# A change to a kernel

A Trainium2 kernel in Tile. Each change is traced through the code before it is run; then its result is given, and at the end why.

## The inputs

From the reference program:

~~~python
D_MODEL = 1024
BATCH = 1
SEQ = 2048
DEPTH = 1
DEC_BATCH = 1
DEC_SEQ = 32
PAST_LEN = 512
CHUNK = 64
D_MIX = D_MODEL
D_POOL = D_MIX // 2
D_HG = D_MIX - D_POOL
POOL_WINDOWS = (2, 4, 8, 16)
N_POOL_GROUPS = len(POOL_WINDOWS)
POOL_GROUP = D_POOL // N_POOL_GROUPS
POOL_HIST = max(POOL_WINDOWS) - 1
HG_HEAD_DIM = 128
HG_HEADS = D_HG // HG_HEAD_DIM
D_IN = D_POOL + 4 * D_HG
D_FF = -(-8 * D_MODEL // (3 * 256)) * 256
EPS = 1e-6
kernel_name = "hymba_pool_hgrn2_stream_step"
_drawn_inputs = setup_inputs
def setup_inputs(seed: int = 0) -> dict:
    key = jax.random.key(seed)
    ks = jax.random.split(key, 20)
    f32 = jnp.float32
    def nrm(k, shape, scale):
        return jax.random.normal(k, shape, f32) * scale
    return {
        "x_prompt": nrm(ks[0], (BATCH, SEQ, D_MODEL), 1.0),
        "x_sample": nrm(ks[1], (DEC_BATCH, DEC_SEQ, D_MODEL), 1.0),
        "cache_pool": nrm(ks[2], (DEPTH, DEC_BATCH, POOL_HIST, D_POOL), 1.0),
        "state_hgrn": nrm(ks[3], (DEPTH, DEC_BATCH, HG_HEADS, HG_HEAD_DIM, HG_HEAD_DIM), 0.5),
        "g_pre_mix": 1.0 + nrm(ks[4], (DEPTH, D_MODEL), 0.05),
        "w_in": nrm(ks[5], (DEPTH, D_MODEL, D_IN), D_MODEL ** -0.5),
        "w_pool": nrm(ks[6], (DEPTH, N_POOL_GROUPS, POOL_GROUP, POOL_GROUP), POOL_GROUP ** -0.5),
        "pool_scale": 1.0 + nrm(ks[7], (DEPTH, D_POOL), 0.05),
        "lb_logits": nrm(ks[8], (DEPTH + 1, D_HG), 0.5),
        "g_hg_norm": 1.0 + nrm(ks[9], (DEPTH, HG_HEAD_DIM), 0.05),
        "w_out": nrm(ks[10], (DEPTH, D_MIX, D_MODEL), D_MIX ** -0.5),
        "g_post_mix": 1.0 + nrm(ks[11], (DEPTH, D_MODEL), 0.05),
        "g_pre_ffn": 1.0 + nrm(ks[12], (DEPTH, D_MODEL), 0.05),
        "w_gate": nrm(ks[13], (DEPTH, D_MODEL, D_FF), D_MODEL ** -0.5),
        "w_up": nrm(ks[14], (DEPTH, D_MODEL, D_FF), D_MODEL ** -0.5),
        "w_down": nrm(ks[15], (DEPTH, D_FF, D_MODEL), D_FF ** -0.5),
        "g_post_ffn": 1.0 + nrm(ks[16], (DEPTH, D_MODEL), 0.05),
    }
def setup_inputs(seed=0):
    import zlib
    import numpy as np
    out = dict(_drawn_inputs(seed))
    spreads = {}
    factors = {}
    for name, (base, spread) in spreads.items():
        noise = np.random.default_rng([zlib.crc32(name.encode()), seed]).standard_normal(out[name].shape)
        drawn = base * np.exp(spread * noise) if base else spread * noise
        out[name] = __import__('jax').numpy.asarray(drawn.astype(out[name].dtype))
    for name, factor in factors.items():
        out[name] = (out[name] * factor).astype(out[name].dtype)
    return out
~~~

## The kernel

This version passes the check below. Parts that the changes do not touch are left out, as marked.

~~~python
from contextlib import ExitStack
import numpy as np
import concourse.bass as bass
import concourse.tile as tile
from concourse import mybir
F32 = mybir.dt.float32
F32R = mybir.dt.float32r
BF16 = mybir.dt.bfloat16
I32 = mybir.dt.int32
AF = mybir.ActivationFunctionType
ALU = mybir.AluOpType
PSUM = bass.MemoryType.PSUM
P = 128
D = 1024
KD = D // P
# ... lines 16 to 20 left out
NS = 32
# ... lines 22 to 24 left out
NU = 39
NT = 22
NSB = 4
STEP = 1900.0
LOOK = 1
LOOKRAW = 2
TMAX = HALF + NS
CHUNK = 128
NCH = HALF // CHUNK
C_ID = 0
C_MASK = P
NGRP = 6
C_RC = C_MASK + NGRP * 16
C_I4 = C_RC + 4 * 16
C_END = C_I4 + NS
# ... lines 40 to 46 stand in the diff
    s = np.arange(P) % 32
    t = np.arange(32)
    m = []
    ev, od = t[0::2], t[1::2]
    m.append(s[:, None] == ev[None, :])
    m.append((s[:, None] == od[None, :]) | (s[:, None] == od[None, :] - 1))
    for lev in (1, 2, 3, 4):
        h = 1 << lev
        tr = t[(t // h) % 2 == 1]
        m.append((s[:, None] // (2 * h) == tr[None, :] // (2 * h)) & ((s[:, None] // h) % 2 == 0))
    for i, mm in enumerate(m):
        c[:, C_MASK + 16 * i:C_MASK + 16 * (i + 1)] = mm.astype(np.float32)
    for g, w in enumerate(WINDOWS):
        c[:, C_RC + 16 * g:C_RC + 16 * (g + 1)] = 1.0 / np.minimum(np.arange(16) + 1, w).astype(np.float32)[None, :]
    c[:, C_I4:C_I4 + NS] = (s[:, None] == t[None, :]).astype(np.float32)
    return c
def body(tc, ins, outs, cst):
    nc = tc.nc
    ctx = ExitStack()
    with ctx:
# ... lines 67 to 69 left out
        SP = ctx.enter_context(tc.tile_pool(name="sp", bufs=2))
        MM = ctx.enter_context(tc.tile_pool(name="mm", bufs=4, space=PSUM))
# ... lines 72 to 75 left out
        def xtile(name, shape=None):
            return UP.tile(shape or [P, TMAX], F32R, tag="u", name=name)
        def mmbank(name="mmb"):
            return MM.tile([P, 512], F32, tag="mm", name=name)
        def axbank(name="axb"):
            return AX.tile([P, 512], F32, tag="ax", name=name)
        def small(name, shape, bufs=4, dt=F32):
            return SP.tile(shape, dt, tag=name, name=name, bufs=bufs)
        def t2(name, shape=None, dt=F32):
            return TP.tile(shape or [P, 512], dt, tag="t", name=name)
        cons = CP.tile([P, C_END], F32, name="cons")
        x_first = []
        rows = t2("rows", [32, P])
        nc.vector.memset(rows, 0.0)
        for i in range(2):
            xt = ztile("xt", [P, D])
            nc.sync.dma_start(out=xt, in_=ins["x_prompt"][0, i * P:(i + 1) * P, :])
            x_first.append((xt, P))
# ... lines 94 to 104 left out
        w_gate = ins["w_gate"][0]
        w_up = ins["w_up"][0]
        w_down = ins["w_down"][0]
        vec = CP.tile([P, 32], F32, name="vec")
        vps = axbank("vps")
        nc.tensor.transpose(vps[:, 0:32], rows, ident[0:32, 0:32])
        nc.vector.tensor_copy(vec, vps[:, 0:32])
        g_pre, g_ffn, p_scale, g_hg = vec[:, 0:8], vec[:, 8:16], vec[:, 16:20], vec[:, 28:29]
        lbt = CP.tile([P, 5, 4], F32, name="lbt")
        lb, oml = lbt[:, 3], lbt[:, 4]
        def gate_bounds():
            la, lz = vec[:, 20:24], vec[:, 24:28]
            nc.vector.tensor_tensor(lbt[:, 0], la, lz, ALU.max)
            nc.vector.tensor_tensor(lbt[:, 1], la, lbt[:, 0], ALU.subtract)
# ... lines 119 to 151 left out
        def mm(out, l, r, start, stop, ns, more=False):
            nc.tensor.matmul(out, l, r, start=start, stop=stop, skip_group_check=more)
            Pace.t += ns
        def rcost(n):
            return max(107.0, n / 2.4 + 2.5)
        class Task:
            def __init__(self, gen, delay=0.0, after=None):
                self.gen, self.ready, self.after, self.done = gen, Pace.t + delay, after, False
                Pace.tasks.append(self)
            def step(self):
                try:
                    self.ready = Pace.t + next(self.gen)
                except StopIteration:
                    self.done = True
                    Pace.tasks.remove(self)
            def finish(self):
                if self.after is not None and not self.after.done:
                    self.after.finish()
                while not self.done:
                    self.step()
# ... lines 172 to 177 left out
        def split(raw):
            hi, lo = [], []
# ... lines 180 to 187 left out
        def raw_cols(w, c0):
            raw = ztile("wraw", [P, KD * P])
            nc.sync.dma_start(out=raw.rearrange("p (k c) -> p k c", c=P), in_=w[:, c0:c0 + P].rearrange("(k p) c -> p k c", p=P))
            return raw
        def raw_rows2(w, k, c0):
            raw = ztile("wrow", [P, 2 * 512])
            nc.sync.dma_start(out=raw.rearrange("p (k c) -> p k c", c=512),
                              in_=w[k * P:(k + 2) * P, c0:c0 + 512].rearrange("(k p) c -> p k c", p=P))
            return raw
        def raw_down(j):
            raw = ztile("wdr", [P, D])
# ... lines 199 to 205 left out
        def want(fn):
            Stream.items.append(fn)
        def ahead(n):
            its = Stream.items
            while Stream.nraw < min(n + LOOKRAW, len(its)):
                its[Stream.nraw] = its[Stream.nraw]()
                Stream.nraw += 1
            while Stream.nsplit < min(n, len(its)):
# ... lines 214 to 223 left out
        def gemm_cols(w, act, n0, n1, ps):
            _, hi, lo = w
# ... lines 226 to 228 left out
            for k, (ah, al) in enumerate(act):
                wh, wl = (x[k // 4][:, (k % 4) * P:(k % 4 + 1) * P] for x in (hi, lo))
                for a, b in ((wh, ah), (wh, al), (wl, ah)):
                    mm(ps[:, 0:n], a, b[:, n0:n1], i == 0, i == cnt - 1, rcost(n))
                    i += 1
                poll()
        def sumsq(src, r, st):
            junk = SP.tile([P, D], BF16, tag="junk", name="junk", bufs=1)
            nc.scalar.activation(junk[0:r, 0:src.shape[1]], src, AF.Square, accum_out=st)
        def rstd_of(st, r, split2=False):
            if split2:
                nc.gpsimd.tensor_scalar(st[0:r, 2:3], st[0:r, 1:2], 1.0 / D, st[0:r, 2:3], ALU.mult, ALU.add)
            else:
                nc.gpsimd.tensor_scalar(st[0:r, 2:3], st[0:r, 0:1], 1.0 / D, EPS, ALU.mult, ALU.add)
# ... lines 243 to 247 left out
        def to_channels(tiles, dst, gcol, col0, seen=None, which=()):
            n = P * len(tiles)
            per = 512 // n
            for k0 in range(0, KD, per):
                ps = axbank("tps")
                for kk in range(per):
                    for i, xn in enumerate(tiles):
                        c = kk * n + i * P
                        nc.tensor.transpose(ps[:, c:c + P], xn[:, (k0 + kk) * P:(k0 + kk + 1) * P], ident)
                        tick(107)
                for kk in range(per):
                    k = k0 + kk
                    src = ps[:, kk * n:(kk + 1) * n]
                    hi, lo = dst[k]
                    nc.scalar.activation(hi[:, col0:col0 + n], src, AF.Copy, scale=gcol[:, k:k + 1])
                    nc.vector.scalar_tensor_tensor(lo[:, col0:col0 + n], src, gcol[:, k:k + 1],
                                                   hi[:, col0:col0 + n].bitcast(F32), ALU.mult, ALU.subtract)
                if seen is not None:
# ... lines 266 to 273 stand in the diff
                        c = kk * 256 + i * P
                        nc.tensor.transpose(ps[:, c:c + P], xn[:, (2 * kp + kk) * P:(2 * kp + kk + 1) * P], ident)
# ... lines 276 to 313 stand in the diff
            for k in range(KD):
                nc.tensor.transpose(ps[:, k * NS:(k + 1) * NS], xn[0:NS, k * P:(k + 1) * P], ident[0:NS, 0:NS])
                tick(60)
            nc.vector.tensor_tensor(raw, ps[:, 0:KD * NS].rearrange("p (k t) -> p k t", t=NS),
                                    gcol.unsqueeze(2).broadcast_to([P, KD, NS]), ALU.mult)
            for k in range(KD if dst else 0):
                hi, lo = dst[k]
                nc.scalar.copy(hi[:, HALF:TMAX], raw[:, k])
                nc.vector.tensor_tensor(lo[:, HALF:TMAX], raw[:, k], hi[:, HALF:TMAX].bitcast(F32), ALU.subtract)
        def sample_sum(dst, ps, nq):
            nc.scalar.copy(dst, ps[0:32, :])
            for q in range(1, nq):
                nc.vector.tensor_tensor(dst, ps[32 * q:32 * q + 32, :], dst, ALU.add)
        def sample_mm(ps, i, n, l, r):
            q = i % 4
            mm(ps[32 * q:32 * q + 32, :], l, r, i < 4, i >= n - 4, 215.0)
# ... lines 330 to 333 left out
        def make_half(B):
            S = Half()
            S.B = B
            S.T = TMAX if B else HALF
            S.tok0 = HALF if B else 0
            S.blocks = [(0, 352), (352, 704), (704, 1056)] if B else [(0, 512), (512, 1024)]
            return S
        def front_norm(S, tg):
            def channels():
                if S.hT is None:
                    S.hT = [(xtile(f"hThi{k}"), xtile(f"hTlo{k}")) for k in range(KD)]
                    if S.B:
                        S.hsr = SP.tile([P, KD, NS], F32, tag="hs", name="hsr", bufs=1)
                        S.ysr = SP.tile([P, KD, NS], F32, tag="ysr", name="ysr", bufs=1)
            early = not S.B and tg == 0
            xs = list(x_first) if early else []
            if early:
                ahead(0)
            for i in range(len(xs), 4):
                xt = ztile("xt", [P, D])
                r0 = S.tok0 + (tg * 4 + i) * P
                nc.sync.dma_start(out=xt, in_=x_p[r0:r0 + P, :])
                xs.append((xt, P))
            if S.B and tg == 1:
                xq = ztile("xts", [NS, D])
                nc.sync.dma_start(out=xq, in_=x_s)
                xs.append((xq, NS))
            yield 1000.0 if S.B else 0.0
            if early:
                channels()
                for a in (0, 2):
                    for xt, r in xs[a:a + 2]:
                        st = new_stat()
                        sumsq(xt, r, st[0:r, 0:1])
                        nc.vector.tensor_scalar(xt, xt, rstd_of(st, r), None, ALU.mult)
                    yield 2000.0
                    yield from to_channels([x for x, _ in xs[a:a + 2]], S.hT, g_pre, a * P, S.seen[tg], (a // 2,))
                return
            rs = []
            for xt, r in xs:
                st = new_stat()
                sumsq(xt, r, st[0:r, 0:1])
                rs.append(rstd_of(st, r))
            for (xt, r), q in zip(xs, rs):
                nc.vector.tensor_scalar(xt, xt, q, None, ALU.mult)
            xq = xs[4][0] if len(xs) > 4 else None
            xs = [x for x, _ in xs[:4]]
            yield 8000.0 if S.B else 6000.0
            channels()
            yield from to_channels(xs, S.hT, g_pre, tg * 512, S.seen[tg], (0, 1))
            if xq is not None:
# ... lines 385 to 398 left out
        def values(S, tg):
# ... lines 400 to 403 left out
            sps = axbank("vsps") if smp else None
            early = not S.B and tg == 0
# ... lines 406 to 409 left out
            for k, tiles in steps:
                if k not in ws:
                    ws[k] = take(1 if early else 2)
                raw, hi, lo = ws[k]
# ... lines 414 to 417 left out
                for kk in range(2):
                    ah, al = S.hT[k + kk]
                    cs = slice(kk * 512, kk * 512 + 512)
# ... lines 421 to 472 left out
        def put_y(S, k, cols, raw):
            hi, lo = S.y[k]
            nc.scalar.copy(hi[:, cols], raw)
            nc.vector.tensor_tensor(lo[:, cols], raw, hi[:, cols].bitcast(F32), ALU.subtract)
        def hgrn(S, H, h):
            B, T = S.B, S.T
# ... lines 479 to 487 left out
            def group(goff, src, pick, n=16):
                for c, j, out in blks:
                    c0 = c * P + 32 * j
# ... lines 491 to 494 left out
            def merge(m, tcur):
                nonlocal toff
                L = 1 << m
# ... lines 498 to 508 left out
            def masked(dst, bank, row0, col0, nch, r):
                bv = bank[row0:row0 + r, col0:col0 + 96 * nch].rearrange("p (c x) -> p c x", x=96)
                for i in range(NGRP):
                    mk = cons[row0:row0 + r, C_MASK + 16 * i:C_MASK + 16 * i + 16].bitcast(I32).unsqueeze(1).broadcast_to([r, nch, 16])
                    src = bv[:, :, 16 * i:16 * i + 16]
                    if i == 1 or i == 2:
                        src = bv[:, :, 16:48].rearrange("p c (b y) -> p c b y", y=4)[:, :, :, 2 * i - 2:2 * i]
# ... lines 516 to 522 left out
                    else:
                        L = 1 << (i - 1)
                        o = dst.rearrange("p c (a two l) -> p c a two l", two=2, l=L)[:, :, :, 1, :]
                        mk = mk.rearrange("p c (a l) -> p c a l", l=L)
                        src = src.rearrange("p c (a l) -> p c a l", l=L)
# ... lines 528 to 546 left out
            for c in range(NCH):
                o = 384 + (c % 4) * 32
                for j in (0, 2):
                    c0 = c * P + 32 * j
# ... lines 551 to 591 left out
            for sb in range(2):
                kps = axbank("kps")
                for c in range(4):
                    c0 = (sb * 4 + c) * P
# ... lines 596 to 635 left out
            if B:
# ... lines 637 to 649 left out
                s1 = small("S0", [P, P], bufs=2)
# ... lines 651 to 670 left out
        def pool_window(S, g, e_t, es):
# ... lines 672 to 690 left out
            else:
                nc.vector.tensor_copy(es[:, 0:HIST], shist[:, g, 0:HIST])
                s1, s2 = small("es1", [P, 48], bufs=2), small("es2", [P, 48], bufs=2)
                S.ds[g] = s2 if w in (2, 8) else s1
                window(es, NS, (s1, s2), S.ds[g], False)
        def pool_mix(S, g, e_t, es):
            S.y[g] = (ztile("yhi", dt=F32R), ztile("ylo", dt=F32R))
            d_t = S.d[g]
            for sbk in range(2):
                ps = axbank("pps")
                mm(ps, wpool[:, g, :], d_t[:, sbk * 512:(sbk + 1) * 512], True, True, 858.0)
                hi, lo = S.y[g]
# ... lines 703 to 720 left out
        def project(S, tg):
            tcB[0] = S.B
            smp = S.B and tg == 1
            yms = [ztile("ym", [P, D]) for _ in range(4)]
            yss = ztile("yms", [NS, D]) if smp else None
            sts = [new_stat() for _ in range(5 if smp else 4)]
            for dh in range(2):
                ds = slice(dh * 512, dh * 512 + 512)
                pss = [mmbank("ops") for _ in range(3)] + [axbank("ops")]
                sps = axbank("osps") if smp else None
                for ki in range(0, KD, 2):
                    k = KORDER[ki]
                    raw, hi, lo = take(2)
                    if k == 6:
                        S.hgrn.finish()
                    elif k == 2:
                        S.pools[2].finish()
                    elif k == 0:
                        S.pools[0].finish()
                    for kk in range(2):
                        ah, al = S.y[k + kk]
                        cs = slice(kk * 512, kk * 512 + 512)
                        for i in range(4):
                            ts = slice((tg * 4 + i) * P, (tg * 4 + i + 1) * P)
                            for n, (a, b) in enumerate(((ah, hi[kk]), (ah, lo[kk]), (al, hi[kk]))):
                                mm(pss[i], a[:, ts], b, ki + kk == 0 and n == 0, ki + kk == KD - 1 and n == 2, rcost(512))
                            poll()
                        if smp:
                            sample_mm(sps, ki + kk, KD, S.ysr[:, k + kk, :], raw[:, cs])
                if dh == 0 and tg == 1:
                    S.post[0].finish()
                for i in range(4):
                    nc.vector.tensor_tensor(yms[i][:, ds], pss[i], S.gpm[:, ds], ALU.mult)
                    sumsq(pss[i], P, sts[i][:, dh:dh + 1])
                if smp:
                    sample_sum(yss[:, ds], sps, 4)
                    sumsq(yss[:, ds], NS, sts[4][0:NS, dh:dh + 1])
                    nc.gpsimd.tensor_tensor(yss[:, ds], yss[:, ds], S.gpm[0:NS, ds], ALU.mult)
                if dh == 0:
                    for i in range(5 if smp else 4):
                        r = P if i < 4 else NS
                        nc.gpsimd.tensor_scalar(sts[i][0:r, 2:3], sts[i][0:r, 0:1], 1.0 / D, EPS, ALU.mult, ALU.add)
            S.post.append(Task(post(S, tg, yms, yss, sts), 0.0, after=S.post[-1] if S.post else None))
        def post(S, tg, yms, yss, sts):
            if tg == 0:
                S.F = {}
                if S.B:
                    S.hs2 = SP.tile([P, KD, NS], F32, tag="hs", name="hs2", bufs=1)
            its = []
            for i in range(5 if yss is not None else 4):
                ym, r = (yms[i], P) if i < 4 else (yss, NS)
                r0 = S.tok0 + (tg * 4 + i) * P if i < 4 else SEQ
                xsrc = x_p[r0:r0 + P, :] if i < 4 else x_s
                its.append((ym, r, r0, xsrc, sts[i], rstd_of(sts[i], r, True)))
            yield 600.0
            def stat2(ym, r):
                s2 = new_stat()
                sumsq(ym, r, s2[0:r, 0:1])
                return rstd_of(s2, r)
            def scaled(it, q, act):
# ... lines 781 to 783 left out
                else:
                    nc.vector.tensor_scalar(ym, ym, q, None, ALU.mult)
            def x_halves(r, xsrc):
                xh = [t2("xr") for _ in range(2)]
                for i in range(2):
                    nc.sync.dma_start(out=xh[i][0:r], in_=xsrc[:, i * 512:(i + 1) * 512])
                return xh
            q = [None] * len(its)
            for n, (ym, r, r0, xsrc, st, rs) in enumerate(its):
                xh = x_halves(r, xsrc)
                for i in range(2):
                    ds = slice(i * 512, (i + 1) * 512)
                    nc.vector.scalar_tensor_tensor(ym[:, ds], ym[:, ds], rs, xh[i][0:r], ALU.mult, ALU.add)
                nc.sync.dma_start(out=x1d[r0:r0 + r, :], in_=ym)
                if n >= 1:
                    q[n - 1] = stat2(*its[n - 1][:2])
                if n == 3:
                    scaled(its[0], q[0], False)
                yield 2100.0
            last = len(its) - 1
            q[last] = stat2(*its[last][:2])
# ... lines 805 to 827 stand in the diff
                    out += [(m - 1, 4), (m - 1, 3)]
                out += [(m, 6), (m, 2), (m, 7), (m, 5)]
            return out + [(n - 1, 4), (n - 1, 3)]
        def hidden(S, pair, blk):
# ... lines 832 to 850 stand in the diff
            yield 2500.0
            zps = axbank("zps")
            for c in range(4):
                mm(zps[:, c * NS:(c + 1) * NS], st[:, c * P:(c + 1) * P], cons[:, C_I4:C_I4 + NS], True, True, 215.0)
            sg = small("sgs", [P, 2 * NS], bufs=2)
            nc.scalar.activation(sg, zps[:, 0:2 * NS], AF.Silu)
            nc.vector.tensor_tensor(S.hsm[:, 2 * pair:2 * pair + 2, :].rearrange("p j t -> p (j t)"),
                                    zps[:, 2 * NS:4 * NS], sg, ALU.mult)
# ... lines 859 to 896 stand in the diff
                    wh, wl = wf[:, 0, kk * P:(kk + 1) * P], wf[:, 1, kk * P:(kk + 1) * P]
# ... lines 898 to 909 stand in the diff
                    M.gate = mats[m - 1] if m % 2 else None
                    M.x = mmbank("gx")
# ... lines 912 to 974 stand in the diff
                nc.sync.dma_start(out=xh[i][0:r], in_=x1d[row0:row0 + r, i * 512:(i + 1) * 512])
            return xh
        def finish(fs, r, row0, out, st):
            xh = residual(row0, r)
            rs = rstd_of(st, r, True)
            for i in range(2):
                ds = slice(i * 512, i * 512 + 512)
                nc.vector.scalar_tensor_tensor(fs[i][0:r], fs[i][0:r], rs, xh[i][0:r], ALU.mult, ALU.add)
                nc.sync.dma_start(out=out[:, ds], in_=fs[i][0:r])
        class Down:
            w = [None] * len(GROUPS)
        def down_load(g):
            W = Down.w[g] = Half()
            W.np = len(GROUPS[g])
            W.r = [(raw_down(2 * p), raw_down(2 * p + 1)) for p in GROUPS[g]]
            W.t1, W.t2, W.t3, W.f = [None] * W.np, [None] * W.np, [None] * W.np, {}
        def down_form(g, p):
            W = Down.w[g]
            hi, lo = xtile("dhi", [P, W.np * 512]), xtile("dlo", [P, W.np * 512])
            for i, (r1, r2) in enumerate(W.r):
                b11, b12, b21, b22 = r1[:, 0:512], r1[:, 512:1024], r2[:, 0:512], r2[:, 512:1024]
                if p == 6:
                    W.t1[i], W.t2[i] = t2("t1"), t2("t2")
                    nc.gpsimd.tensor_tensor(W.t1[i], b12, b11, ALU.subtract)
                    nc.gpsimd.tensor_tensor(W.t2[i], b22, W.t1[i], ALU.subtract)
                elif p == 7:
                    W.t3[i] = t2("t3")
                    nc.gpsimd.tensor_tensor(W.t3[i], b22, b12, ALU.subtract)
                elif p == 4:
                    nc.gpsimd.tensor_tensor(W.t2[i], b21, W.t2[i], ALU.subtract)
                src = {1: b11, 2: b21, 3: b22, 4: W.t2[i], 5: W.t1[i], 6: W.t2[i], 7: W.t3[i]}[p]
                cs = slice(i * 512, (i + 1) * 512)
                nc.scalar.copy(hi[:, cs], src)
                nc.vector.tensor_tensor(lo[:, cs], src, hi[:, cs].bitcast(F32), ALU.subtract)
            W.f[p] = (hi, lo)
# ... lines 1010 to 1014 left out
        def down(halves):
            units = [(g, S, tp) for g in range(len(GROUPS)) for S in halves for tp in range(4)]
            U = [Half() for _ in units]
            acc = {}
            sacc = [axbank("sacc") for _ in range(2)]
# ... lines 1020 to 1022 left out
            def fetch(n, p):
                if n < len(units):
                    g, S, tp = units[n]
                    W = Down.w[g]
                    tl = t2("hst", [P, len(GROUPS[g]), 2, P], F32R)
                    nc.sync.dma_start(out=tl.bitcast(F32), in_=S.hd[g][p - 1, tp])
                    U[n].h[p] = tl
            def product(n, p, ps, start):
                g = units[n][0]
                W, h = Down.w[g], U[n].h.pop(p)
                hi, lo = W.f[p]
                for i in range(W.np):
                    cs = slice(i * 512, (i + 1) * 512)
                    ah, al, wh, wl = h[:, i, 0, :], h[:, i, 1, :], hi[:, cs], lo[:, cs]
                    for k, (a, b) in enumerate(((ah, wh), (ah, wl), (al, wh))):
                        mm(ps, a, b, start and i == 0 and k == 0, i == W.np - 1 and k == 2, rcost(512), not start)
                    poll()
            def plus(n, dst, ps):
# ... lines 1041 to 1049 stand in the diff
                f = acc[t][:, dh * 512:dh * 512 + 512]
                if t not in stats:
                    stats[t] = [new_stat(), 0, {}]
                st, _, fs = stats[t]
                sumsq(f, P, st[:, dh:dh + 1])
                if dh == 0:
                    nc.gpsimd.tensor_scalar(st[:, 2:3], st[:, 0:1], 1.0 / D, EPS, ALU.mult, ALU.add)
                fg = fs[dh] = t2("fg")
                (nc.vector if n == len(units) - 1 else nc.gpsimd).tensor_tensor(fg, f, gpf[0][:, dh * 512:dh * 512 + 512], ALU.mult)
                stats[t][1] += 1
                if stats[t][1] == 2:
                    finish(fs, P, t * P, outs[0][0, t * P:(t + 1) * P, :], st)
            def step(n, p):
                g, S, tp = units[n]
                last = g == len(GROUPS) - 1
                u = U[n]
                t = (8 if S.B else 0) + tp
                if p == 1:
                    for q in (t, t + 4):
                        if q not in acc:
                            acc[q] = ztile("acc", [P, D])
                    u.x = mmbank("dx")
                    product(n, 1, u.x, True)
                    plus(n, acc[t][:, 0:512], u.x)
                elif p == 2:
                    z = mmbank("dz")
                    product(n, 2, z, True)
                    add(acc[t][:, 0:512], z)
                    if last:
                        half_done(n, t, 0)
                elif p == 6:
                    product(n, 6, u.x, False)
                    plus(n, acc[t + 4][:, 0:512], u.x)
                elif p == 7:
                    u.y = axbank("dy")
                    product(n, 7, u.y, True)
                elif p == 5:
                    product(n, 5, u.x, False)
                    plus(n, acc[t + 4][:, 512:1024], u.x)
                    add(acc[t + 4][:, 512:1024], u.y)
                    if last:
                        half_done(n, t + 4, 1)
                elif p == 4:
                    product(n, 4, u.y, False)
                    add(acc[t + 4][:, 0:512], u.y)
                    if last:
                        half_done(n, t + 4, 0)
                else:
                    product(n, 3, u.x, False)
                    if g == 0:
                        nc.scalar.copy(acc[t][:, 512:1024], u.x)
                    else:
                        add(acc[t][:, 512:1024], u.x)
                    if last:
                        half_done(n, t, 1)
            def sample(g):
                W = Down.w[g]
# ... lines 1107 to 1111 left out
            def sample_out():
                facc = ztile("facc", [NS, D])
                st = new_stat()
                fs = []
                for dh in range(2):
                    ds = slice(dh * 512, dh * 512 + 512)
                    sample_sum(facc[:, ds], sacc[dh], 4)
                    sumsq(facc[:, ds], NS, st[0:NS, dh:dh + 1])
                    if dh == 0:
                        nc.gpsimd.tensor_scalar(st[0:NS, 2:3], st[0:NS, 0:1], 1.0 / D, EPS, ALU.mult, ALU.add)
# ... lines 1122 to 1149 left out
        for S in halves:
# ... lines 1151 to 1160 left out
        with tc.manual_schedule(engines={mybir.EngineType.PE}):
# ... lines 1162 to 1205 left out
~~~

## The check

Each version is built for the chip and then run in the instruction-level simulator with its race detector on. The run must end, and the outputs must be finite and agree with the reference within bounds. A version can fail by a data race, a semaphore race, a deadlock, NaN or inf, wrong values, a read of memory that it has not written, or a refusal by the build. The simulator fills memory that was never written with NaN and refuses most reads of bytes that still belong to an earlier tile. Tile gives a tile its slot at its first write; tiles of one tag take their slots in the order in which the code first writes them, while other ready work may be reordered; a deadlock over slots is found when the kernel is built.

## Change 1, to the kernel above

~~~diff
--- before.py
+++ after.py
@@ -40,7 +40,8 @@
 NPAIR = NJ // 2
 GROUPS = [[0]] + [[p, p + 1] for p in range(1, NPAIR, 2)]
 PRODUCTS = (1, 2, 3, 4, 5, 6, 7)
-PREP = 6
+PREP = 4
+LEAD = 6
 def shape_constants():
     c = np.zeros((P, C_END), np.float32)
     c[:, C_ID:C_ID + P] = np.eye(P, dtype=np.float32)
@@ -266,8 +267,8 @@
                     for i in which:
                         seen[i] = k0 + per
                 yield (700.0 if seen is None and tcB[0] else 400.0) * per
-        def to_raw(tiles, raws, gcol, c0):
-            for kp in range(4):
+        def to_raw(tiles, raws, gcol, c0, minus=None):
+            for kp in (0, 2, 1, 3):
                 ps = axbank("tps")
                 for kk in range(2):
                     for i, xn in enumerate(tiles):
@@ -276,38 +277,47 @@
                         tick(107)
                 for kk in range(2):
                     k = 2 * kp + kk
-                    src, dst = ps[:, kk * 256:kk * 256 + 256], raws[kp][:, kk * 512 + c0:kk * 512 + c0 + 256]
-                    if kk == 0:
+                    cs = slice(kk * 512 + c0, kk * 512 + c0 + 256)
+                    src, dst = ps[:, kk * 256:kk * 256 + 256], raws[kp][:, cs]
+                    if kp < 2 and minus is not None:
+                        nc.vector.scalar_tensor_tensor(dst, src, gcol[:, k:k + 1], minus[kp][:, cs], ALU.mult, ALU.subtract)
+                    elif kp >= 2 if minus is not None else kk == 0:
                         nc.scalar.activation(dst, src, AF.Copy, scale=gcol[:, k:k + 1])
                     else:
                         nc.vector.tensor_scalar(dst, src, gcol[:, k:k + 1], None, ALU.mult)
                 yield 800.0
         def form(src):
-            hl = []
-            for r in src:
-                hi, lo = xtile("fhi", [P, D]), xtile("flo", [P, D])
+            hl = [(xtile("fhi", [P, D]), xtile("flo", [P, D])) for _ in src]
+            for r, (hi, lo) in zip(src, hl):
                 nc.scalar.copy(hi, r)
+            for r, (hi, lo) in zip(src, hl):
                 nc.vector.tensor_tensor(lo, r, hi.bitcast(F32), ALU.subtract)
-                hl.append((hi, lo))
             return hl
-        def sums(dst, a, b, op, engines):
-            for d, x, y, eng in zip(dst, a, b, engines):
-                eng.tensor_tensor(d, x, y, op)
+        def sums(dst, a, b, op):
+            for d, x, y in zip(dst, a, b):
+                nc.vector.tensor_tensor(d, x, y, op)
         def first_forms(S, raws):
             S.b11, S.b21 = raws[0:2], raws[2:4]
-            S.F[1], S.F[2] = form(S.b11), form(S.b21)
+            S.F[1] = form(S.b11)
+            yield 2000.0
+            S.F[2] = form(S.b21)
         def last_forms(S, raws):
-            b12, b22 = raws[0:2], raws[2:4]
-            v, g = nc.vector, nc.gpsimd
+            t1, b22 = raws[0:2], raws[2:4]
             t2s = [ztile("t2s", [P, D]) for _ in range(2)]
-            sums(S.b11, b12, S.b11, ALU.subtract, (v, g))
-            sums(t2s, b22, S.b11, ALU.subtract, (v, g))
+            sums(t2s, b22, t1, ALU.subtract)
+            yield 1000.0
             S.F[6] = form(t2s)
-            sums(b12, b22, b12, ALU.subtract, (g, g))
-            S.F[7] = form(b12)
-            S.F[5] = form(S.b11)
-            sums(S.b21, S.b21, t2s, ALU.subtract, (g, g))
+            yield 2000.0
+            sums(S.b11, t2s, S.b11, ALU.subtract)
+            yield 2000.0
+            S.F[7] = form(S.b11)
+            yield 2500.0
+            S.F[5] = form(t1)
+            yield 2500.0
+            sums(S.b21, S.b21, t2s, ALU.subtract)
+            yield 2500.0
             S.F[4] = form(S.b21)
+            yield 2500.0
             S.F[3] = form(b22)
         def sample_to_channels(xn, dst, gcol, raw):
             ps = axbank("stps")
@@ -805,23 +815,29 @@
             scaled(its[1], q[1], True)
             yield 500.0 if S.B else 1200.0
             raws = [ztile(f"h2raw{kp}", [P, D]) for kp in range(4)]
-            yield from to_raw(yms[0:2], raws, g_ffn, 0)
+            minus = S.b11 if tg else None
+            yield from to_raw(yms[0:2], raws, g_ffn, 0, minus)
             scaled(its[2], q[2], False)
             scaled(its[3], q[3], True)
             if last == 4:
                 scaled(its[4], q[4], False)
             yield 500.0 if S.B else 1500.0
-            yield from to_raw(yms[2:4], raws, g_ffn, 256)
-            (first_forms if tg == 0 else last_forms)(S, raws)
+            yield from to_raw(yms[2:4], raws, g_ffn, 256, minus)
             if last == 4:
                 sample_to_channels(yss, None, g_ffn, S.hs2)
+            yield 300.0
+            yield from (first_forms if tg == 0 else last_forms)(S, raws)
         def order_of(n, lead):
             out = []
             for a in range(0, lead, 2):
                 out += [(a, 1), (a + 1, 1), (a, 2), (a + 1, 2)]
             if lead:
-                out += [(0, 6), (0, 7), (1, 6), (0, 5), (1, 7), (0, 4), (0, 3), (1, 5), (2, 6), (1, 4), (1, 3), (2, 7),
-                        (3, 6), (2, 5), (3, 7), (2, 4), (2, 3), (3, 5)]
+                out += [(0, 6), (1, 6), (0, 7), (0, 5), (1, 7), (1, 5), (0, 4), (0, 3)]
+                for m in range(2, lead):
+                    if m % 2 == 0:
+                        out += [(m, 6), (m - 1, 4), (m - 1, 3), (m, 7)]
+                    else:
+                        out += [(m, 6), (m - 1, 5), (m, 7), (m - 1, 4), (m - 1, 3), (m, 5)]
             for m in range(lead, n):
                 out.append((m, 1))
                 if m:
@@ -832,19 +848,33 @@
             a11, a21, a12, a22 = blk
             g = next(i for i, grp in enumerate(GROUPS) if pair in grp)
             pi = GROUPS[g].index(pair)
+            blk.clear()
             s1, s2, s3 = (t2("hs") for _ in range(3))
-            nc.gpsimd.tensor_tensor(s1, a21, a22, ALU.add)
-            nc.gpsimd.tensor_tensor(s2, s1, a11, ALU.subtract)
-            nc.gpsimd.tensor_tensor(s3, a11, a21, ALU.subtract)
-            for p, src in ((1, a11), (2, a12), (4, a22), (6, s2), (5, s1), (7, s3), (3, s2)):
-                if p == 3:
-                    nc.gpsimd.tensor_tensor(s2, a12, s2, ALU.subtract)
-                hi, lo = t2("hhi", dt=F32R), t2("hlo", dt=F32R)
-                nc.scalar.copy(hi, src)
-                nc.vector.tensor_tensor(lo, src, hi.bitcast(F32), ALU.subtract)
+            v = nc.vector
+            v.tensor_tensor(s1, a21, a22, ALU.add)
+            v.tensor_tensor(s2, s1, a11, ALU.subtract)
+            src = {1: a11, 2: a12, 4: a22, 5: s1, 6: s2, 7: s3}
+            del blk, a22, s1
+            yield
+            for p in (1, 7, 4, 6, 2, 5, 3):
+                if p == 7:
+                    v.tensor_tensor(s3, a11, a21, ALU.subtract)
+                    del a11, a21, s3
+                if p == 5:
+                    v.tensor_tensor(s2, a12, s2, ALU.subtract)
+                    src[3] = s2
+                    del a12, s2
+                hi = t2("hhi", dt=F32R)
+                nc.scalar.copy(hi, src[p])
+                yield
+                lo = t2("hlo", dt=F32R)
+                v.tensor_tensor(lo, src.pop(p), hi.bitcast(F32), ALU.subtract)
                 for i, tl in enumerate((hi, lo)):
                     nc.sync.dma_start(out=S.hd[g][p - 1, :, :, pi, i, :].rearrange("t p c -> p t c"),
                                       in_=tl.bitcast(F32).rearrange("p (t c) -> p t c", c=P))
+                del hi, lo, tl
+                if p != 3:
+                    yield
         def sample_hidden(S, pair, sps):
             st = t2("sT")
             nc.vector.tensor_copy(st, sps)
@@ -859,38 +889,64 @@
         def gate_up(S, on_last):
             mats = [Half() for _ in range(2 * NPAIR)]
             for m, M in enumerate(mats):
-                M.w, M.r = (w_up if m % 2 else w_gate), [None, None]
-            slots = order_of(len(mats), 4)
+                M.w, M.r, M.f, M.held = (w_up if m % 2 else w_gate), [None, None], {}, m < 4 or m >= LEAD
+                M.early, M.formed, M.sampled = None, set(), not S.B
+            slots = order_of(len(mats), LEAD)
             S.hd = [DP.tile([7, 4, P, len(grp), 2, P], F32, name=f"hd{S.B}{g}") for g, grp in enumerate(GROUPS)]
             if S.B:
                 S.hsm = ztile("hsm", [P, NJ, NS])
-            def load(m, i):
-                if m < len(mats) and mats[m].r[i] is None:
-                    mats[m].r[i] = raw_cols(mats[m].w, (m // 2 * 2 + i) * P)
-            def prep(m, p):
+            jobs, later = [], []
+            def load(m, p):
                 M = mats[m]
-                load(m, 0)
-                if p not in (1, 2):
-                    load(m, 1)
+                if m < LEAD and p == 1:
+                    M.early = raw_cols(M.w, m // 2 * 2 * P)
+                elif p == (6 if m < LEAD else 1):
+                    M.r[0] = raw_cols(M.w, m // 2 * 2 * P)
+                if p == 6:
+                    M.r[1] = raw_cols(M.w, (m // 2 * 2 + 1) * P)
+            def prep_sum(m, p):
+                M = mats[m]
                 r1, r2 = M.r
                 if p == 6:
                     M.s1, M.s2 = t2("s1"), t2("s2")
-                    nc.gpsimd.tensor_tensor(M.s1, r2[:, 0:512], r2[:, 512:1024], ALU.add)
-                    nc.gpsimd.tensor_tensor(M.s2, M.s1, r1[:, 0:512], ALU.subtract)
+                    nc.vector.tensor_tensor(M.s1, r2[:, 0:512], r2[:, 512:1024], ALU.add)
+                    nc.vector.tensor_tensor(M.s2, M.s1, r1[:, 0:512], ALU.subtract)
                 elif p == 7:
                     M.s3 = t2("s3")
-                    nc.gpsimd.tensor_tensor(M.s3, r1[:, 0:512], r2[:, 0:512], ALU.subtract)
+                    nc.vector.tensor_tensor(M.s3, r1[:, 0:512], r2[:, 0:512], ALU.subtract)
                 elif p == 3:
-                    nc.gpsimd.tensor_tensor(M.s2, r1[:, 512:1024], M.s2, ALU.subtract)
-                src = {1: lambda: r1[:, 0:512], 2: lambda: r1[:, 512:1024], 4: lambda: r2[:, 512:1024],
-                       5: lambda: M.s1, 6: lambda: M.s2, 7: lambda: M.s3, 3: lambda: M.s2}[p]()
-                wf = xtile("wf", [P, 2, 512])
-                nc.scalar.copy(wf[:, 0], src)
-                nc.vector.tensor_tensor(wf[:, 1], src, wf[:, 0].bitcast(F32), ALU.subtract)
-                M.f[p] = wf
-                if m >= 3 and p in (6, 7):
-                    load(m + 1, p - 6)
+                    nc.vector.tensor_tensor(M.s2, r1[:, 512:1024], M.s2, ALU.subtract)
+                    M.formed.add(0)
+                    del r1, r2
+                    drop(M)
+            def drop(M):
+                for i in M.formed if M.sampled else ():
+                    M.r[i] = None
+            def source(M, p):
+                if p in (1, 2):
+                    r = M.r[0] if M.early is None else M.early
+                    return r[:, (p - 1) * 512:p * 512]
+                return M.r[1][:, 512:1024] if p == 4 else {5: "s1", 6: "s2", 7: "s3", 3: "s2"}[p]
+            def prep_hi(m, p):
+                M = mats[m]
+                wf = M.f[p] = xtile("wf", [P, 2, 512])
+                src = source(M, p)
+                nc.scalar.copy(wf[:, 0], getattr(M, src) if isinstance(src, str) else src)
+            def prep_lo(m, p):
+                M = mats[m]
+                wf, src = M.f[p], source(M, p)
+                nc.vector.tensor_tensor(wf[:, 1], getattr(M, src) if isinstance(src, str) else src,
+                                        wf[:, 0].bitcast(F32), ALU.subtract)
+                if isinstance(src, str) and p != 6:
+                    delattr(M, src)
+                if p == 2:
+                    M.early = None
+                if p == 4:
+                    M.formed.add(1)
+                    drop(M)
             def product(M, p, ps, start):
+                while p not in S.F:
+                    S.post[1].step()
                 wf, F = M.f.pop(p), S.F[p]
                 for kk in range(4):
                     bh, bl = (x[:, (kk % 2) * 512:(kk % 2) * 512 + 512] for x in F[kk // 2])
@@ -898,12 +954,27 @@
                     for n, (a, b) in enumerate(((wh, bh), (wh, bl), (wl, bh))):
                         mm(ps, a, b, start and kk == 0 and n == 0, kk == 3 and n == 2, rcost(512), not start)
                     poll()
-            def close(M, c):
+            def close(M, name):
+                c = getattr(M, name)
                 if M.gate is None:
-                    nc.scalar.activation(c, c, AF.Silu)
-            def times(M, c, name):
-                if M.gate is not None:
+                    later.append(lambda: nc.scalar.activation(c, c, AF.Silu))
+                else:
                     nc.vector.tensor_tensor(c, c, getattr(M.gate, name), ALU.mult)
+            def sampled(m, M):
+                if not S.B:
+                    return
+                S.post[1].finish()
+                sps = M.sps = axbank("gsps") if m % 2 == 0 else mats[m - 1].sps
+                for i in range(2):
+                    c0 = (m % 2) * 256 + i * P
+                    for k in range(KD):
+                        q = k % 4
+                        mm(sps[32 * q:32 * q + 32, c0:c0 + P], S.hs2[:, k, :], M.r[i][:, k * P:(k + 1) * P],
+                           k < 4, k >= 4, 31.0)
+                M.sampled = True
+                drop(M)
+                if m % 2:
+                    Task(sample_hidden(S, m // 2, sps))
             def step(m, p):
                 M = mats[m]
                 if p == 1:
@@ -912,63 +983,96 @@
                     product(M, 1, M.x, True)
                     M.c11 = t2("c11")
                     nc.scalar.copy(M.c11, M.x)
+                    if not M.held:
+                        M.p1, M.c11 = M.c11, t2("c11")
                 elif p == 2:
-                    z = axbank("gz")
-                    product(M, 2, z, True)
-                    nc.vector.tensor_tensor(M.c11, z, M.c11, ALU.add)
-                    close(M, M.c11)
-                    times(M, M.c11, "c11")
+                    if M.held:
+                        z = axbank("gz")
+                        product(M, 2, z, True)
+                        nc.vector.tensor_tensor(M.c11, z, M.c11, ALU.add)
+                        close(M, "c11")
+                    else:
+                        product(M, 2, M.x, False)
+                        if M.gate is None:
+                            nc.scalar.activation(M.c11, M.x, AF.Silu)
+                        else:
+                            nc.vector.tensor_tensor(M.c11, M.x, M.gate.c11, ALU.mult)
                 elif p == 6:
-                    product(M, 6, M.x, False)
+                    if not M.held:
+                        M.x = mmbank("gx")
+                    product(M, 6, M.x, not M.held)
                     M.c21 = t2("c21")
-                    nc.scalar.copy(M.c21, M.x)
-                    if S.B:
-                        sps = M.sps = axbank("gsps") if m % 2 == 0 else mats[m - 1].sps
-                        load(m, 1)
-                        for i in range(2):
-                            c0 = (m % 2) * 256 + i * P
-                            for k in range(KD):
-                                q = k % 4
-                                mm(sps[32 * q:32 * q + 32, c0:c0 + P], S.hs2[:, k, :], M.r[i][:, k * P:(k + 1) * P],
-                                   k < 4, k >= 4, 56.0)
-                        if m % 2:
-                            Task(sample_hidden(S, m // 2, sps))
+                    if M.held:
+                        nc.scalar.copy(M.c21, M.x)
+                    else:
+                        nc.vector.tensor_tensor(M.c21, M.x, M.p1, ALU.add)
+                    sampled(m, M)
                 elif p == 7:
                     M.y = axbank("gy")
                     product(M, 7, M.y, True)
                 elif p == 5:
                     product(M, 5, M.x, False)
                     M.c22 = t2("c22")
-                    nc.scalar.copy(M.c22, M.x)
-                    nc.vector.tensor_tensor(M.c22, M.y, M.c22, ALU.add)
-                    close(M, M.c22)
-                    times(M, M.c22, "c22")
+                    if M.held:
+                        nc.scalar.copy(M.c22, M.x)
+                    else:
+                        nc.vector.tensor_tensor(M.c22, M.x, M.p1, ALU.add)
+                    def rest():
+                        nc.vector.tensor_tensor(M.c22, M.y, M.c22, ALU.add)
+                        close(M, "c22")
+                    later.append(rest)
                 elif p == 4:
                     product(M, 4, M.y, False)
                     nc.vector.tensor_tensor(M.c21, M.y, M.c21, ALU.add)
-                    close(M, M.c21)
-                    times(M, M.c21, "c21")
+                    close(M, "c21")
                 else:
                     product(M, 3, M.x, False)
                     M.c12 = t2("c12")
+                    src = M.x
+                    if not M.held:
+                        src = M.c12
+                        nc.vector.tensor_tensor(M.c12, M.x, M.p1, ALU.add)
+                        M.p1 = None
                     if M.gate is None:
-                        nc.scalar.activation(M.c12, M.x, AF.Silu)
+                        nc.scalar.activation(M.c12, src, AF.Silu)
                     else:
-                        nc.vector.tensor_tensor(M.c12, M.x, M.gate.c12, ALU.mult)
-                        hidden(S, m // 2, (M.c11, M.c12, M.c21, M.c22))
-            for M in mats:
-                M.f = {}
-            done = 0
+                        nc.vector.tensor_tensor(M.c12, src, M.gate.c12, ALU.mult)
+                        jobs.append(hidden(S, m // 2, [M.c11, M.c12, M.c21, M.c22]))
+                        mats[m - 1] = mats[m] = None
+            def job():
+                if jobs and next(jobs[0], 0) == 0:
+                    jobs.pop(0)
+            nl = ns = nh = nlo = 0
+            def advance(n):
+                nonlocal nl, ns, nh, nlo
+                while nl < min(n + PREP + 6, len(slots)):
+                    load(*slots[nl])
+                    nl += 1
+                while ns < min(n + PREP + 3, len(slots)):
+                    prep_sum(*slots[ns])
+                    ns += 1
+                while nh < min(n + PREP + 2, len(slots)):
+                    prep_hi(*slots[nh])
+                    nh += 1
+                while nlo < min(n + PREP + 1, len(slots)):
+                    prep_lo(*slots[nlo])
+                    nlo += 1
             S.post[0].finish()
             for n, (m, p) in enumerate(slots):
-                if n == 8:
-                    S.post[1].finish()
-                while done < min(n + PREP + 1, len(slots)):
-                    prep(*slots[done])
-                    done += 1
-                    if done == len(slots):
-                        on_last()
+                advance(n)
+                for fn in later[:]:
+                    later.remove(fn)
+                    fn()
+                job()
+                if len(jobs) > 1:
+                    job()
+                if n == len(slots) - 6:
+                    on_last()
                 step(m, p)
+            for fn in later:
+                fn()
+            later.clear()
+            return jobs
         def residual(row0, r):
             xh = [t2("x1r") for _ in range(2)]
             for i in range(2):
@@ -1041,9 +1145,7 @@
                 if units[n][0] == 0:
                     nc.scalar.copy(dst, ps)
                 else:
-                    e = t2("pe")
-                    nc.scalar.copy(e, ps)
-                    nc.gpsimd.tensor_tensor(dst, dst, e, ALU.add)
+                    add(dst, ps)
             def add(dst, ps):
                 nc.vector.tensor_tensor(dst, ps, dst, ALU.add)
             def half_done(n, t, dh):
~~~

### Trace

1. The diff, in order.
- PREP goes from 6 to 4, and LEAD = 6 is new.
- `to_raw`: k-pair order (0, 2, 1, 3), with an optional `minus` operand. It touches `tps` banks and `h2raw` tiles.
- `form`, `sums`, `first_forms`, `last_forms`: become staged with yields, elementwise work moves to Vector, tag "u".
- `post`: passes `minus`, and forms come after `sample_to_channels`.
- `order_of`: a new tail for the lead matrices, general in `lead`.
- `hidden`: becomes a generator with order 1, 7, 4, 6, 2, 5, 3, tag "t", DRAM `S.hd`.
- `gate_up`: `held`, `early`, four look-ahead counters, `later`, `jobs`. PSUM tags "mm" (`gx`) and "ax" (`gz`, `gy`, `gsps`).
- `plus` in `down`: an `add` directly from PSUM.

2. `to_raw` and the forms. In tg 1, `minus` is `S.b11`, so raws[0:2] become b12 − b11 = t1. Then t2s = b22 − t1. `sums(S.b11, t2s, S.b11, SUBTRACT)` gives b22 − b12 + b11 − b11 = b22 − b12, the old F[7] source. F[5] takes t1 and F[4] takes b21 − t2s. F[1] copied b11 during post[0], before b11 is overwritten. Each Vector instruction has at most one PSUM input (`src`), with `minus` in SBUF. The algebra holds.

3. Can `product` ask for F[p] before it exists? `while p not in S.F: S.post[1].step()` drives the generator. F[1] and F[2] come from post[0], finished by `S.post[0].finish()`. The generator writes 6, 7, 5, 4, 3 in turn, so the loop ends with p present.

4. `hidden`. s1 = a21 + a22, s2 = s1 − a11, s3 = a11 − a21. Source 6 (s2) is popped before p == 5 rewrites s2 as a12 − s2 for source 3. Source 2 (a12) is popped before the `del`. Every key is written before its read, and the values match the old code.

5. Deferred work in `later`. After (m, 5), `rest` adds `M.y`, which must then hold product 7 alone. The main loop runs `later` before `step` of the next slot, so even with (m, 4) next, the read is traced before product 4 accumulates. A gate's Silu for c22 comes one slot later again: (0,5), (1,7) runs `rest`, (1,5) runs the Silu, and the up matrix's `rest` multiplies in the slot after that. For c11, (0,2) queues the Silu and it runs before `step(1,2)`. The order of values is right.

6. Slot order with lead = 6. The loop `for a in range(0, lead, 2)` gives:
- n = 0..3: (0,1) (1,1) (0,2) (1,2)
- n = 4..7: (2,1) (3,1) (2,2) (3,2)
- n = 8..11: (4,1) (5,1) (4,2) (5,2)
- n = 12 onward: (0,6) (1,6) (0,7) (0,5) (1,7) (1,5) (0,4) (0,3) (2,6) ...

With 22 matrices, each m has p = 3 last, so setting `mats[m]` to None there is harmless to later slots.

7. PSUM tag "mm" over those slots. The pool is `MM = ... bufs=4, space=PSUM`, and `mmbank` always uses tag "mm" with a [P, 512] F32 tile, one 2 KiB bank. In `step`, p == 1 keeps `M.x = mmbank("gx")` for every m, followed by `product(M, 1, M.x, True)`.
- n = 0: x0 takes bank slot 1.
- n = 1: x1 takes slot 2.
- n = 4: x2 takes slot 3.
- n = 5: x3 takes slot 4.
- n = 8: x4 wants a fifth slot.

Is any of x0..x3 free by n = 8? `M.held` is `m < 4 or m >= LEAD`, so m = 0..3 are all held. For a held matrix, p == 2 uses `axbank("gz")` and leaves `M.x` alone. p == 6 runs `product(M, 6, M.x, not M.held)`, that is start False, adding onto the same bank. p == 5 and p == 3 add to it too. The last access of x0 is in (0,3), at n = 19. None of the four can be released before then.

8. Does the non-held treatment save the fifth bank? It makes m = 4 finish its first bank at (4,2), n = 10, and open a new one at (4,6). That shortens how long x4 lives but still needs a bank at n = 8. Matrix 5 needs another at n = 9, before (4,2). The peak demand is x0, x1, x2, x3, x4, x5 = 6 banks against 4. The old call `order_of(len(mats), 4)` peaked at exactly 4 in its lead, which agrees with the pool size and confirms the count.

9. Could the scheduler run (0,6)..(0,3) before (4,1)? All of these are matmuls on TensorE, and the main part runs under `tc.manual_schedule(engines={mybir.EngineType.PE})`, which fixes that engine's order as written. The calls inside are left out, but the hand-built slot order and `poll` pacing rest on it. Thus (4,1) waits for a bank that needs (0,3), and (0,3) stands behind (4,1) in TensorE's order. PSUM cannot lend more: the Trainium skill's PSUM page gives 8 banks per partition, and the tag takes only its four slots.

10. Remaining places. The `wf` look-ahead is at most PREP + 2 = 6 slots ahead; with the current one that is 7 "u" tiles, beside 28 for seven F forms, 35 against NU = 39. `source` reads `M.early` for p 1 and 2 of m < 6, loaded at p == 1. For m >= 6, `M.r[0]` is loaded at p == 1 and `M.r[1]` at p == 6, each before its `prep_sum`. The sample product reads both `M.r` entries, and `drop` waits for `M.sampled`. `plus` now reads PSUM on Vector with an SBUF second operand, which is legal. Tag "t" grows through p1 and the c tiles of two more matrices; against NT = 22 it is not needed for the verdict.

11. Weighing. The sums, the deferred closes and the look-ahead are consistent. The certain fault is the first write of x4 in `step(4, 1)`: four "mm" slots are held by x0..x3, whose last readers and writers follow on the same in-order TensorE stream. That cycle holds on every schedule, and the build should report it as a slot deadlock before any value is simulated.

Verdict before the run: it deadlocks (chance of passing: 4 in 100).

### Result

The version deadlocked.

~~~text
DeadlockException: Deadlock detected!
Tile gx_4222 (needed by I-4223, InstMatmult from kernel.py::154) is waiting for a slot of tag 'mm' of pool 'mm' (bufs=4); all of that tag's slots are held by gx_3936, gx_3969, gx_4068, gx_4103.
If the tiles on a line above must be live at the same time, raise bufs= for their tag or give some of them another tag.
  line 1305, in kernel: nc, arrays = build(inputs)
  line 1300, in build: with tile.TileContext(nc) as tc:
~~~

## Trying a fix

Steps 7 to 9 of the trace found this. The message's `gx_3936`, `gx_3969`, `gx_4068` and `gx_4103` are x0 to x3, and `gx_4222`, needed by I-4223, is x4 in `step(4, 1)`. A repair must give the short first groups of matrices 4 and 5 banks outside tag "mm".

~~~diff
--- before.py
+++ after.py
@@ -980,5 +980,5 @@
                 if p == 1:
                     M.gate = mats[m - 1] if m % 2 else None
-                    M.x = mmbank("gx")
+                    M.x = mmbank("gx") if M.held else axbank("gx")
                     product(M, 1, M.x, True)
                     M.c11 = t2("c11")
~~~

x4 and x5 now live in "ax" only over slots 8 to 11, where no `gz` or `gy` is open. Their second banks come at (4,6) and (5,6), after (0,3) and (1,3) have freed "mm". `tps` banks of a running `post` share "ax" and drain by themselves. The hidden risks are tag "t", whose recount peaks near 19 of 22, and the raw-weight slots, whose count is left out. Chance of passing: 72 in 100.

The patched version produced NaN or inf.

~~~text
NonfiniteError: hdFalse5_3906 has 32768 nan elements, 50%
~~~

### A second try, on top of the first

The first cure held: the build ends, and a fault that the deadlock hid now shows. `hdFalse5` is `S.hd[5]` of the first half, for pairs 9 and 10. A load by `fetch` covers P x 2 x 2 x P = 65536 elements, so 32768 NaN, 50%, is one pair's share. Change 1 made `hidden` a generator with 14 yields, thus 15 resumptions. Pair 10 enters `jobs` in `step(21, 3)`, the last slot, and is never resumed. Pair 9 enters 13 slots earlier and gets about twelve, so products 5 and 3 lack stores too. `gate_up` then does `return jobs`; its caller is left out and unchanged, so it likely ignores them. A repair must run every store before `down` reads. Draining inside `gate_up`, after `later`, serves both halves.

~~~diff
--- before.py
+++ after.py
@@ -1073,4 +1073,6 @@
                 fn()
             later.clear()
+            while jobs:
+                job()
             return jobs
         def residual(row0, r):
~~~

`job` pops a generator once it ends, so the loop ends with both pairs stored, and `later` has completed every c tile by then. In tag "t" pair 10 holds at most eight tiles at a time, beside whatever `on_last` and the tasks hold, which should stay under 22. The returned list is empty, so a caller that did run it would lose nothing. A further hidden fault in left-out lines is the remaining risk. Chance of passing: 84 in 100.

The patched version passed the check.

The run confirms the two lines together, in simulation and not on a chip: 7 products of all pairs are stored before `down` reads them. Both cure their faults and keep `LEAD = 6`; the price is interleaving, since the remaining jobs are traced in one block. "A repair must give" is too strong: a shorter lead would also have cured the first fault. That the caller ignores `jobs` was a guess at left-out lines. The first try also rested on the left-out `bufs` of tag "ax"; the printed code does not show that the tag has room for x4 and x5.

## Why change 1 failed

The rule for the first fault comes from the message and the printed `bufs=4`: it is a deadlock when a new tile of a tag is to be first written while all slots of that tag are held by tiles whose last use waits for work that comes behind that write in the fixed order. Before the change, `order_of(len(mats), 4)` protected these lines, since its lead opened exactly as many banks as the pool lends.

The rule for the second comes from Python and the simulator's NaN fill: a generator traces only the part that is resumed, and a store never traced leaves its DRAM bytes unwritten. Before the change, `hidden` was a plain call that traced all its stores at once.

On a chip. The build stops while the instructions are being ordered, so no program exists and nothing reaches a chip.

The trace in hindsight. The forecast of a deadlock was right, and by the true cause. Steps 7 to 9 decided it, and their slot numbers 8, 9 and 19 and the peak of 6 banks against 4 hold on a recount. Step 9 rested on the left-out lines inside `tc.manual_schedule`; the message confirms the cycle.

Step 10 is false where it says "at most PREP + 2 = 6 slots ahead; with the current one that is 7". The loop `while nh < min(n + PREP + 2, len(slots))` reaches slot n + 5, so the current slot and five more make 6 `wf` tiles, and its "35 against NU = 39" should be 34.

Step 11 is false where it puts the "last readers" of x0 to x3 on the TensorE stream. TensorE does not read PSUM: the last reader is the Silu on ScalarE or the multiply on VectorE in `step(m, 3)`. Each waits for product 3, which stands behind (4,1) in TensorE's order, so the cycle remains.

The trace named no second fault. Step 4 checked the values inside `hidden` but not whether the generator is run to its end, and step 11 weighed only the sums, the deferred closes and the look-ahead. The NaN run showed the gap. The patched version keeps the staged forms and the deferred closes, so its pass supports steps 2 to 5 as far as the values go.

To carry over. When a schedule opens more accumulation groups before closing the first, count the PSUM tiles of each tag that are live at each new first write against `bufs`, from the group's first product to the last read of its tile. When a call becomes a generator, count its resumptions up to the last slot and find the line that drains what is left.
